# Two-layer encoder with four gated attention branches over 256 tokens

A Trainium2 kernel in Tile, and a series of changes to it. Each change is traced through the code, then its result is given.

Each layer is a list of units (projections, gates, branch outputs, output projection) cut into subs, 640 over both layers, and every sub consumes one 1024-column weight tile. A weight tile is loaded four subs ahead by `dma_w` and split two subs ahead into float32r high and low halves, and three matmuls per product accumulate into a `ps_main` tile. The last sub of a unit evicts its PSUM tile through the Vector and Scalar engines; only the first unit of layer 0 is held until `j == 11`. Block moves of a transposition wait in `post`, one closure per sub, and the attention stages wait in `side`, one entry per sub, so both are interleaved with the projections. The framework adds the semaphores from the order of accesses in the code, and pools with fixed slot counts per tag bound what can be live.

## The inputs

The reference program's inputs, by name, type and shape:

~~~text
x: float32 [1, 256, 2048]
norm_g: float32 [2, 2048]
w_in: float32 [2, 2048, 16384]
gate_b: float32 [2, 4, 2048]
a_sink: float32 [2, 4]
b_rpb: float32 [2, 4, 15, 31]
d_q_norm: float32 [2, 128]
d_k_norm: float32 [2, 128]
w_branch: float32 [2, 4, 512, 2048]
w_out: float32 [2, 2048, 2048]
final_norm_g: float32 [2048]
~~~

## The kernel

This version passes the check below.

~~~python
from contextlib import ExitStack
import numpy as np
import concourse.bass as bass
import concourse.tile as tile
from concourse import mybir
from concourse._compat import with_exitstack
F32 = mybir.dt.float32
F32R = mybir.dt.float32r
BF16 = mybir.dt.bfloat16
AF = mybir.ActivationFunctionType
ALU = mybir.AluOpType
AX = mybir.AxisListType
PSUM = bass.MemoryType.PSUM
P = 128
SEQ = 256
D = 2048
KT = D // P
DEPTH = 2
HD = 128
GRID_W = 64
ROWS = SEQ // GRID_W
EPS = 1e-6
SCALE = HD ** -0.5
NEG = -1e30
NSUB = 640
OFF = {"aq": 0, "ak": 512, "av": 768, "az": 1024, "bq": 1536, "bk": 2048, "bv": 2560, "bz": 3072,
       "cq": 3584, "ck": 5120, "cv": 5632, "cz": 6144, "dq": 6656, "dk": 7168, "dv": 7424, "dz": 7680,
       "g": 8192}
BR = "ABCD"
TOK = (np.arange(SEQ) % 64) * 4 + np.arange(SEQ) // 64
DPERM = np.r_[0:32, 64:96, 32:64, 96:128]
def unit_list(layer):
    u = []
    def proj(*names):
        u.extend(("M", n, 0) for n in names)
    def gates(x):
        for n in range(4):
            u.append(("G", x, n))
            u.append(("R", x, n))
    proj("ck", "cv", "cq0", "cq1", "cq2", "cz")
    proj("akdk", "avdv", "aq", "az")
    gates("C")
    proj("dq", "dz")
    gates("A")
    proj("bk", "bv", "bq", "bz")
    gates("D")
    gates("B")
    for n in range(4):
        u.append(("P", "o", n))
    return u
def unit_subs(kind):
    return 2 if kind == "R" else 8
def sub_list(layer):
    subs = [(ui, si) for ui, (kind, _, _) in enumerate(unit_list(layer)) for si in range(unit_subs(kind))]
    if layer == 0:
        subs.remove((1, 0))
        subs.insert(1, (1, 0))
    return subs
@with_exitstack
def encoder_kernel(ctx: ExitStack, tc: tile.TileContext, a: dict, out: bass.AP):
    nc = tc.nc
    LD = 4
    LS = 2
    NBUSY = 10
    const = ctx.enter_context(tc.tile_pool(name="const", bufs=1))
    per = ctx.enter_context(tc.tile_pool(name="per", bufs=1))
    stp = ctx.enter_context(tc.tile_pool(name="stp", bufs=13))
    wpool = ctx.enter_context(tc.tile_pool(name="wpool", bufs=4))
    wk = ctx.enter_context(tc.tile_pool(name="wk", bufs=2))
    sm = ctx.enter_context(tc.tile_pool(name="sm", bufs=3))
    ps_main = ctx.enter_context(tc.tile_pool(name="ps_main", bufs=2, space=PSUM))
    ps_sc = ctx.enter_context(tc.tile_pool(name="ps_sc", bufs=2, space=PSUM))
    ps_tp = ctx.enter_context(tc.tile_pool(name="ps_tp", bufs=2, space=PSUM))
    uid = [0]
    def nm(s):
        uid[0] += 1
        return f"{s}_{uid[0]}"
    def st(dt=F32):
        return stp.tile([P, 4, SEQ], dt, tag="st", name=nm("st"))
    def f32(ap):
        return ap.bitcast(F32)
    raw_q = {}
    wstate = {}
    def hold(t, after):
        if after is not None:
            nc.gpsimd.tensor_copy(t[:, 0:1], after)
    def dma_w(j, after=None):
        if j < NSUB:
            t = wpool.tile([P, 1024], F32, tag="raw", name=nm("raw"))
            hold(t, after)
            nc.sync.dma_start(t, a["w"][j])
            raw_q[j] = t
    def split_w(j):
        if j < NSUB:
            raw = raw_q.pop(j)
            hi = wpool.tile([P, 1024], F32R, tag="whi", name=nm("whi"), bufs=3)
            lo = wpool.tile([P, 1024], F32R, tag="wlo", name=nm("wlo"), bufs=3)
            for c in (slice(0, 512), slice(512, 1024)) if j == 0 else (slice(0, 1024),):
                last = halves(raw[:, c], hi[:, c], lo[:, c])
            wstate[j] = (hi, lo)
            return last
        return None
    NV = DEPTH * (KT + 4)
    x0 = st().rearrange("p a b -> p (a b)")[:, 0:NV + 2 * SEQ]
    vec = const.tile([P, NV], F32, name="vec")
    xT = {0: x0[:, NV:].rearrange("p (k t) -> p k t", k=2)}
    xm = [per.tile([P, 2, 512], F32, name=f"xm{n}") for n in range(4)]
    def dma_x(i, after=None):
        if 0 < i < 8:
            xT[i] = st()[:, 0:2, :]
            hold(xT[i][:, 0, :], after)
            nc.sync.dma_start(xT[i], a["x"][:, 2 * i:2 * i + 2, :])
    nc.sync.dma_start(x0, a["x0"])
    raw_q[0] = wpool.tile([P, 1024], F32, tag="raw", name=nm("raw"))
    for q in range(2):
        c = slice(q * 512, (q + 1) * 512)
        nc.sync.dma_start(raw_q[0][:, c], a["w"][0][:, c])
    dma_w(1, x0[:, 0:1])
    dma_x(1, raw_q[0][:, 0:1])
    dma_w(2, raw_q[0][:, 512:513])
    dma_x(2, raw_q[1][:, 0:1])
    dma_w(3, xT[1][:, 0, 0:1])
    assert LD == 4
    ones = const.tile([P, P], F32, name="ones")
    nc.vector.memset(ones, 1.0)
    warm = const.tile([P, 1], F32, name="warm")
    zero = const.tile([P, 1], F32, name="zero")
    def sqrt_table(col):
        nc.scalar.activation(warm, col, AF.Sqrt)
        nc.vector.tensor_scalar(zero, warm, -1.0, None, ALU.is_lt)
    sqrt_table(ones[:, 0:1])
    busy = ps_sc.tile([P, 512], F32, tag="sc", name=nm("busy"))
    for i in range(NBUSY):
        nc.tensor.matmul(busy[:, 0:P], ones, ones, start=True, stop=True)
    nc.vector.tensor_copy(vec, x0[:, 0:NV])
    g_sb = vec[:, 0:DEPTH * KT].rearrange("p (l k) -> p l k", l=DEPTH)
    sink = vec[:, DEPTH * KT:].rearrange("p (l h) -> p l h", l=DEPTH)
    nsink = const.tile([P, DEPTH, 4], F32, name="nsink")
    nc.vector.tensor_scalar(nsink, sink, -1.0, None, ALU.mult)
    tab = const.tile([P, 640], F32, name="tab")
    ident = tab[:, 0:128]
    cos1, sin1 = (tab[:, c:c + 256].rearrange("p (b d) -> p b d", b=2) for c in (128, 384))
    msk = const.tile([P, 1664], BF16, name="msk")
    cmask = msk[:, 0:1024].rearrange("p (b m) -> p b m", b=2)
    amask = msk[:, 1024:1536].rearrange("p (b m) -> p b m", b=2)
    bmask = msk[:, 1536:1664].rearrange("p (b m) -> p b m", b=2)
    def squares(ss, n, blk):
        s = wk.tile([P, 512], F32, tag="t2", name=nm("sq"))
        nc.scalar.activation(s, xm[n][:, blk, :], AF.Square, accum_out=ss[:, blk, n:n + 1])
        return s
    def rsqrt(v, n, tag):
        s = sm.tile([P, n], F32, tag="rs" + tag, name=nm("rs"))
        y = sm.tile([P, n], F32, tag="ry" + tag, name=nm("ry"))
        nc.scalar.activation(s, v, AF.Sqrt, bias=zero)
        nc.vector.reciprocal(y, s)
        nc.vector.scalar_tensor_tensor(s, y, -0.5, y, op0=ALU.mult, op1=ALU.mult)
        nc.vector.tensor_tensor(s, s, v, op=ALU.mult)
        nc.vector.scalar_tensor_tensor(y, s, 1.5, y, op0=ALU.add, op1=ALU.mult)
        return y
    hs = {}
    def h_tile(n):
        hs[n] = per.tile([P, 2, 4, SEQ], F32R, tag=f"h{n}", name=nm("h"))
        return hs[n]
    def h_split(layer, kt, x):
        t = hs[kt // 4][:, :, kt % 4, :]
        g = g_sb[:, layer, kt:kt + 1] if layer else x0[:, kt:kt + 1]
        halves(x, t[:, 0, :], t[:, 1, :], g)
    def mm3(o, ah, al, bh, bl, start, stop):
        nc.tensor.matmul(o, ah, bh, start=start, stop=False)
        nc.tensor.matmul(o, ah, bl, start=False, stop=False)
        nc.tensor.matmul(o, al, bh, start=False, stop=stop)
    def mm_m(outs, hi, lo, sh, sl, kt0, nk, lo_last=False):
        h3 = hi.rearrange("p (k m) -> p k m", k=2)
        l3 = lo.rearrange("p (k m) -> p k m", k=2)
        for k in range(2 if lo_last else 0):
            kt = kt0 + k
            for a, b in ((sh, h3), (sl, h3), (sh, l3)):
                for blk, o in outs:
                    nc.tensor.matmul(o, a(kt)[:, blk * P:(blk + 1) * P], b[:, k, :],
                                     start=kt == 0 and a is sh and b is h3, stop=kt == nk - 1 and b is l3)
        for k in range(0 if lo_last else 2):
            kt = kt0 + k
            for blk, o in outs:
                s = slice(blk * P, (blk + 1) * P)
                mm3(o, sh(kt)[:, s], sl(kt)[:, s], h3[:, k, :], l3[:, k, :], kt == 0, kt == nk - 1)
    S = {}
    def layer_stats(layer, ss):
        t = sm.tile([P, 2, 2], F32, tag="ssp", name=nm("ssp"))
        v = sm.tile([P, 2], F32, tag="ssv", name=nm("ssv"))
        nc.vector.tensor_tensor(t, ss[:, :, 0:2], ss[:, :, 2:4], op=ALU.add)
        nc.vector.tensor_tensor(v, t[:, :, 0], t[:, :, 1], op=ALU.add)
        nc.vector.tensor_scalar(v, v, 1.0 / D, EPS, ALU.mult, ALU.add)
        S["rc"] = rsqrt(v, 2, "x")
        ev = sm.tile([P, 2], F32, tag="ev", name=nm("ev"))
        nc.vector.tensor_scalar(ev, v, EPS, None, ALU.mult)
        S["ev"] = ev
        S["rcq"] = sm.tile([P, 2], F32, tag="rcq", name=nm("rcq"))
        nc.vector.tensor_scalar(S["rcq"], S["rc"], SCALE, None, ALU.mult)
    def d_tables(layer, w):
        t = wk.tile([P, 2, 2, 2, HD], F32, tag="u", name=nm("dx"), bufs=1)
        nc.sync.dma_start(t[:, 0].rearrange("p t b d -> p (t b d)"), a["tabx"])
        g = t[:, 1, 0, 0, :]
        nc.sync.dma_start(g, a["dn"][layer, w].partition_broadcast(P))
        o = sm.tile([P, 2, 2, HD], F32, tag="dt", name=nm("dt"), bufs=1)
        for i, c, c2, n in ((0, 0, 0, HD), (1, 0, 64, 64), (1, 64, 0, 64)):
            nc.vector.tensor_tensor(o[:, i, :, c:c + n], t[:, 0, i, :, c:c + n],
                                    g[:, c2:c2 + n].unsqueeze(1).to_broadcast([P, 2, n]), op=ALU.mult)
        S["dt"] = o[:, 0], o[:, 1]
    def rope(ps, dst, blk, cos, sin, scale=None):
        n = ps.shape[-1]
        t = wk.tile([P, 512], F32, tag="t1", name=nm("t1"), bufs=1)[:, 0:n]
        u, o, t3 = (y.rearrange("p (h d) -> p h d", d=HD) for y in (ps, dst, t))
        def mul(out, x, tb, c, w):
            y = tb[:, blk, c:c + w].unsqueeze(1).to_broadcast([P, n // HD, w])
            if scale is None:
                nc.vector.tensor_tensor(out, x, y, op=ALU.mult)
            else:
                nc.vector.scalar_tensor_tensor(out, x, scale, y, op0=ALU.mult, op1=ALU.mult)
        mul(o, u, cos, 0, HD)
        for c in (0, 64):
            mul(t3[:, :, c:c + 64], u[:, :, 64 - c:128 - c], sin, c, 64)
        nc.vector.tensor_tensor(dst, dst, t, op=ALU.add)
    def halves(u, hi, lo, scale=None):
        if scale is None:
            return (nc.scalar.activation(hi, u, AF.Copy),
                    nc.vector.tensor_tensor(lo, u, f32(hi), op=ALU.subtract))
        return (nc.scalar.activation(hi, u, AF.Copy, scale=scale),
                nc.vector.scalar_tensor_tensor(lo, u, scale, f32(hi), op0=ALU.mult, op1=ALU.subtract))
    def ev_v(ps, key):
        S[key] = [vview(st(F32R)), vview(st(F32R))]
        for blk in range(2):
            hi, lo = (t[:, blk, :] for t in S[key])
            halves(ps[:, blk, :], hi, lo, S["rc"][:, blk:blk + 1])
    def vview(t):
        return t.rearrange("p a b -> p (a b)").rearrange("p (k m) -> p k m", k=2)
    def turn(u, dst, post, done=None, step=3):
        n = u.shape[-1]
        t = wk.tile([P, 2, 512], F32, tag="T", name=nm("T"), bufs=1)[:, :, 0:n]
        x = t.rearrange("p b (h d) -> p h b d", d=HD)
        y = dst.rearrange("p h (b t) -> p h b t", b=2)
        moves = [(c, a) for c in range(0, P, 32) for a in range(0, P, 32)]
        def f(k):
            if k == 0:
                nc.vector.transpose(t, u)
            for c, a in moves[k * step:(k + 1) * step]:
                nc.scalar.activation(y[c:c + 32, :, :, a:a + 32], x[a:a + 32, :, :, c:c + 32], AF.Copy)
            if (k + 1) * step >= len(moves) and done:
                done()
        post.extend(lambda k=k: f(k) for k in range(-(-len(moves) // step)))
    def turn_split(u, tmp, hi, lo, post, step=3):
        t = tmp.rearrange("p (h t) -> p h t", t=SEQ)
        turn(u, t, post, lambda: halves(t, hi, lo), step)
    def k_pair(x, u, tmp, post, step=3):
        t = st(F32R)
        S[x + "kh"], S[x + "kl"] = t[:, 0:2, :], t[:, 2:4, :]
        turn_split(u, tmp, S[x + "kh"], S[x + "kl"], post, step)
    def ev_M(layer, name, ps, post):
        rc = [S["rcq" if name[1] == "q" and name[0] != "d" else "rc"][:, blk:blk + 1] for blk in range(2)]
        x, kind = name[0].upper(), name[1]
        if kind == "v":
            ev_v(ps, {"avdv": "avdv", "bv": "Bv", "cv": "Cv"}[name])
            if x == "B":
                b_mask()
            return
        u = wk.tile([P, 2, 512], F32, tag="u", name=nm("u"), bufs=1)
        key = x + name[1:]
        for blk in range(2):
            p, o = ps[:, blk, :], u[:, blk, :]
            if kind == "z":
                s = wk.tile([P, 512], F32, tag="t2", name=nm("zs"))
                nc.scalar.activation(s, p, AF.Sigmoid, scale=rc[blk])
                nc.vector.scalar_tensor_tensor(o, p, rc[blk], s, op0=ALU.mult, op1=ALU.mult)
            elif x == "B":
                nc.scalar.activation(o, p, AF.Copy, scale=rc[blk])
            elif x == "C" or name == "aq":
                rope(p, o, blk, cos1, sin1, rc[blk])
            elif name == "akdk":
                rope(p[:, 0:256], o[:, 0:256], blk, cos1, sin1, rc[blk])
                d_squares(p[:, 256:512], 4, blk)
                if blk == 0:
                    S["dku"] = per.tile([P, 2, 256], F32, tag="dku", name=nm("dku"))
                rope(p[:, 256:512], S["dku"][:, blk, :], blk, *S["dt"])
            else:
                d_squares(p, 0, blk)
                rope(p, o, blk, *S["dt"])
        if name == "akdk":
            k_pair("A", u[:, :, 0:256], u[:, 0, :], post)
        elif x == "C" or kind == "z":
            S[key] = st()
            turn(u, S[key], post)
        else:
            S[key + "h"], S[key + "l"] = st(F32R), st(F32R)
            if x == "D":
                d_norms()
                k_pair("D", S["dku"], S["dku"].rearrange("p b m -> p (b m)"), post, 4)
            turn_split(u, u.rearrange("p b m -> p (b m)"), S[key + "h"], S[key + "l"], post, 4 if x == "D" else 3)
    def turned(n=4):
        return wk.tile([P, 4, SEQ], F32, tag="T", name=nm("T"), bufs=1)[:, 0:n, :]
    def d_squares(p, c, blk):
        n = p.shape[-1] // HD
        if c == 4 and blk == 0:
            S["dv"] = sm.tile([P, 2, 6], F32, tag="dv", name=nm("dv"))
        s = wk.tile([P, 512], F32, tag="t2", name=nm("dsq"))[:, 0:n * HD]
        nc.scalar.activation(s, p, AF.Square)
        nc.vector.tensor_reduce(S["dv"][:, blk, c:c + n], s.rearrange("p (h d) -> p h d", d=HD), axis=AX.X, op=ALU.add)
    def d_norms():
        dv = S["dv"]
        for blk in range(2):
            nc.vector.tensor_scalar(dv[:, blk, :], dv[:, blk, :], 1.0 / HD, S["ev"][:, blk:blk + 1], ALU.mult, ALU.add)
        f = rsqrt(dv.rearrange("p b h -> p (b h)"), 12, "d").rearrange("p (b h) -> p b h", b=2)
        fq = sm.tile([P, 2, 4], F32, tag="fq", name=nm("fq"))
        nc.vector.tensor_scalar(fq, f[:, :, 0:4], SCALE, None, ALU.mult)
        S["fq"] = fq
        for blk in range(2):
            for h in range(2):
                k = S["dku"][:, blk, h * HD:(h + 1) * HD]
                nc.vector.tensor_scalar(k, k, f[:, blk, 4 + h:5 + h], None, ALU.mult)
    def head_v(x, h):
        if x == "A":
            return S["avdv"], (h // 2) * HD
        if x == "D":
            return S["avdv"], 256 + (h // 2) * HD
        return S[x + "v"], h * HD
    def attn_slots(x, layer):
        items = [(h, blk) for h in range(4) for blk in range(2)]
        I = {}
        H = {}
        def s1(t):
            h, blk = items[t]
            qs = slice(blk * P, (blk + 1) * P)
            sc = ps_sc.tile([P, 512], F32, tag="sc", name=nm("sc"))
            if x == "C":
                kt = S["Ck"][:, h, :]
                nc.tensor.matmul(sc[:, 0:SEQ], S["Cq0"][:, h, qs], kt, start=True, stop=True)
                nc.tensor.matmul(sc[:, 256:384], S["Cq1"][:, h, qs], kt[:, qs], start=True, stop=True)
                nc.tensor.matmul(sc[:, 384:512], S["Cq2"][:, h, qs], kt[:, qs], start=True, stop=True)
            else:
                kv = h // 2 if x in "AD" else h
                mm3(sc[:, 0:SEQ], S[x + "qh"][:, h, qs], S[x + "ql"][:, h, qs], S[x + "kh"][:, kv, :],
                    S[x + "kl"][:, kv, :], True, True)
            I[t] = {"sc": sc}
        def s2(t):
            h, blk = items[t]
            it = I[t]
            n = 512 if x == "C" else SEQ
            sc = it["sc"]
            mx = sm.tile([P, 1], F32, tag="mx", name=nm("mx"))
            ng = sm.tile([P, 1], F32, tag="ng", name=nm("ng"))
            den = sm.tile([P, 1], F32, tag="den", name=nm("den"))
            p = wk.tile([P, 512], F32, tag="p", name=nm("p"), bufs=3)
            if x == "D":
                f = S["fq"][:, blk, h:h + 1]
                nc.vector.tensor_reduce(mx, sc[:, 0:n], axis=AX.X, op=ALU.max)
                nc.vector.tensor_scalar(ng, mx, -1.0, f, ALU.mult, ALU.mult)
                nc.scalar.activation(p[:, 0:n], sc[:, 0:n], AF.Exp, bias=ng, scale=f, accum_out=den)
            else:
                if x == "A":
                    m = amask[:, blk, :]
                elif x == "C":
                    m = cmask[:, blk, :]
                else:
                    m = S[f"bias{blk}"][:, h, :]
                if x == "B":
                    nc.vector.tensor_tensor_reduce(
                        out=p[:, 0:n].rearrange("p (j m) -> p j m", j=4), in0=sc[:, 0:n].rearrange("p (j m) -> p j m", j=4),
                        in1=m.rearrange("p (m j) -> p j m", j=4), op0=ALU.add, op1=ALU.max, scale=1.0, scalar=-3e38,
                        accum_out=mx)
                else:
                    nc.vector.tensor_tensor_reduce(out=p[:, 0:n], in0=sc[:, 0:n], in1=m, op0=ALU.add, op1=ALU.max,
                                                   scale=1.0, scalar=-3e38, accum_out=mx)
                if x == "A":
                    nc.vector.tensor_scalar(ng, mx, -1.0, nsink[:, layer, h:h + 1], ALU.mult, ALU.min)
                else:
                    nc.vector.tensor_scalar(ng, mx, -1.0, None, ALU.mult)
                nc.scalar.activation(p[:, 0:n], p[:, 0:n], AF.Exp, bias=ng, scale=1.0, accum_out=den)
            if x == "A":
                es = sm.tile([P, 1], F32, tag="es", name=nm("es"))
                nc.scalar.activation(es, sink[:, layer, h:h + 1], AF.Exp, bias=ng, scale=1.0)
                it["es"] = es
            it["p"], it["den"] = p, den
        def s3(t):
            h, blk = items[t]
            it = I[t]
            p, den = it["p"], it["den"]
            if x == "A":
                nc.vector.tensor_tensor(den, den, it["es"], op=ALU.add)
            if x == "C":
                own = p[:, blk * P:(blk + 1) * P]
                nc.vector.tensor_tensor(p[:, 256:384], p[:, 256:384], p[:, 384:512], op=ALU.add)
                nc.vector.tensor_tensor(own, own, p[:, 256:384], op=ALU.add)
            rd = sm.tile([P, 1], F32, tag="rd", name=nm("rd"))
            nc.vector.reciprocal(rd, den)
            nc.vector.tensor_scalar(p[:, 0:SEQ], p[:, 0:SEQ], rd, None, ALU.mult)
        def s4(t):
            h, blk = items[t]
            it = I.pop(t)
            if blk == 0:
                H[h] = ps_tp.tile([P, 2, SEQ], F32, tag="tp", name=nm("tp"))
            for k in range(2):
                nc.tensor.transpose(H[h][:, k, blk * P:(blk + 1) * P], it["p"][:, k * P:(k + 1) * P], ident)
        def s5(h):
            hi = wk.tile([P, 2, SEQ], F32R, tag="pth", name=nm("pth"))
            lo = wk.tile([P, 2, SEQ], F32R, tag="ptl", name=nm("ptl"))
            halves(H.pop(h), hi, lo)
            H[h] = hi, lo
        def s6(h):
            (vh, vl), vo = head_v(x, h)
            vs = slice(vo, vo + HD)
            y = ps_tp.tile([P, SEQ], F32, tag="tp", name=nm("y"))
            ph, pl = H.pop(h)
            for k in range(2):
                mm3(y, vh[:, k, vs], vl[:, k, vs], ph[:, k, :], pl[:, k, :], k == 0, k == 1)
            H[h] = y
        def s7(h):
            if h == 0:
                S[x + "yh"] = st(F32R)
                S[x + "yl"] = st(F32R)
            yz = wk.tile([P, SEQ], F32, tag="yz", name=nm("yz"), bufs=1)
            nc.vector.tensor_tensor(yz, H.pop(h), S[x + "z"][:, h, :], op=ALU.mult)
            halves(yz, S[x + "yh"][:, h, :], S[x + "yl"][:, h, :])
        n = len(items)
        slots = []
        for t in range(n + 7):
            ops = []
            for lag, fn in ((3, s4), (2, s3), (1, s2), (0, s1)):
                if 0 <= t - lag < n:
                    ops.append((fn, t - lag))
            for lag, fn in ((6, s7), (5, s6), (4, s5)):
                i = t - lag
                if 0 <= i < n and items[i][1] == 1:
                    ops.append((fn, items[i][0]))
            slots.append(ops)
        return slots
    def b_bias(layer):
        for blk in range(2):
            t = st()
            S[f"bias{blk}"] = t
            for jl in range(2):
                j = 2 * blk + jl
                for r in range(ROWS):
                    src = bass.AP(a["rpb"].tensor, ((layer * ROWS + r) * GRID_W + j) * 16 * 127 + 63 - j,
                                  [[4 * 16 * 127 - 4, 16], [127, 16], [1, GRID_W]])
                    p0 = jl * 64 + r * 16
                    nc.sync.dma_start(t[p0:p0 + 16].rearrange("p a b -> p (a b)").rearrange("p (a b) -> p a b", a=16), src)
    def b_mask():
        for blk in range(2):
            t = S[f"bias{blk}"].rearrange("p a b -> p (a b)").rearrange("p (a b) -> p a b", a=16)
            nc.vector.tensor_tensor(t, t, bmask[:, blk, :].unsqueeze(1).to_broadcast([P, 16, GRID_W]), op=ALU.add)
    def ev_gate(layer, x, n, ps):
        b = BR.index(x)
        gb = S.pop("gb")
        G = wk.tile([P, 2, 512], F32, tag="G", name=nm("G"), bufs=1)
        for blk in range(2):
            nc.vector.scalar_tensor_tensor(G[:, blk, :], ps[:, blk, :], S["rc"][:, blk:blk + 1], gb,
                                           op0=ALU.mult, op1=ALU.add)
        nc.scalar.activation(G, G, AF.Sigmoid)
        S["G"] = G
    def ev_branch(x, n, ps, post):
        G = S.pop("G")
        if x == "C":
            S[f"m{n}"] = per.tile([P, 2, 512], F32, tag=f"m{n}", name=nm("m"))
        m = S[f"m{n}"]
        for blk in range(2):
            o = m if x == "C" else G
            nc.vector.tensor_tensor(o[:, blk, :], ps[:, blk, :], G[:, blk, :], op=ALU.mult)
        if x != "C":
            nc.vector.tensor_tensor(m, m, G, op=ALU.add)
        if x == "B":
            S[f"mh{n}"], S[f"ml{n}"] = st(F32R), st(F32R)
            turn_split(m, m.rearrange("p b m -> p (b m)"), S[f"mh{n}"], S[f"ml{n}"], post, 6)
    def ev_out(n, ps, post):
        nc.vector.tensor_tensor(xm[n], ps, xm[n], op=ALU.add)
        for blk in range(2):
            s = squares(F["ss"], n, blk)
        if n == 0:
            sqrt_table(s[:, 0:1])
        h_tile(n)
        t = wk.tile([P, 4, SEQ], F32, tag="u", name=nm("u"), bufs=1)
        def split():
            for c in range(4):
                h_split(1, 4 * n + c, t[:, c, :])
        turn(xm[n], t, post, split, 6)
    F = {}
    def new_sums():
        F["ss"] = sm.tile([P, 2, 4], F32, tag="ss", name=nm("ss"))
    def fin_start():
        for h in range(2):
            F[h] = st().rearrange("p a b -> p (a b)")
            nc.sync.dma_start(F[h], a["fg"][0:1, h * 1024:(h + 1) * 1024].partition_broadcast(P))
        F["x"] = {}
    def ev_last(n, blk, ps):
        x = xm[n][:, blk, :]
        ss = F["ss"]
        nc.vector.tensor_tensor(x, ps, x, op=ALU.add)
        s = squares(ss, n, blk)
        if n == 0:
            sqrt_table(s[:, 0:1])
        o = x if n < 3 else wk.tile([P, 512], F32, tag="p", name=nm("xo"), bufs=3)
        nc.vector.scalar_tensor_tensor(o, x, -0.5, F[n // 2][:, (n % 2) * 512:(n % 2 + 1) * 512],
                                       op0=ALU.mult, op1=ALU.mult)
        F["x"][n, blk] = o
        if n == 2:
            t = sm.tile([P, 1], F32, tag=f"sv{blk}", name=nm("sv"), bufs=1)
            F["v", blk] = t
            nc.vector.tensor_tensor(t, ss[:, blk, 0:1], ss[:, blk, 1:2], op=ALU.add)
            nc.vector.tensor_tensor(t, t, ss[:, blk, 2:3], op=ALU.add)
            nc.vector.tensor_scalar(t, t, 1.0 / D, EPS, ALU.mult, ALU.add)
        if n == 3:
            y, v, r = (sm.tile([P, 1], F32, tag=f"f{k}{blk}", name=nm("f"), bufs=1) for k in "yvr")
            nc.scalar.activation(y, ss[:, blk, 3:4], AF.Sqrt, scale=1.0 / D, bias=F["v", blk])
            nc.vector.scalar_tensor_tensor(v, ss[:, blk, 3:4], 1.0 / D, F["v", blk], op0=ALU.mult, op1=ALU.add)
            nc.vector.reciprocal(y, y)
            nc.vector.scalar_tensor_tensor(r, y, v, y, op0=ALU.mult, op1=ALU.mult)
            nc.vector.scalar_tensor_tensor(r, r, -3.0, y, op0=ALU.add, op1=ALU.mult)
            for m in range(4):
                t = F["x"][m, blk]
                if m == 1:
                    nc.scalar.activation(t, t, AF.Copy, scale=r)
                else:
                    nc.vector.tensor_scalar(t, t, r, None, ALU.mult)
                (nc.scalar if m == 1 else nc.sync).dma_start(out[:, blk, m * 512:(m + 1) * 512], t)
    def h_tiles(i):
        if i < 8:
            for c in range(2):
                h_split(0, 2 * i + c, xT[i][:, c, :])
    def dma_xm(n):
        hold(xm[n][:, 0, :], xT[min(n + 5, 7)][:, 0, 0:1])
        nc.sync.dma_start(xm[n], a["xm"][:, :, n * 512:(n + 1) * 512])
    def first_squares(n):
        for blk in range(2):
            squares(F["ss"], n, blk)
    new_sums()
    for n in range(4):
        h_tile(n)
    h_tiles(0)
    split_w(0)
    split_w(1)
    def dma_const(t, name, after):
        hold(t, after)
        nc.sync.dma_start(t, a[name])
    early = {3: lambda: dma_const(tab, "tab", xT[4][:, 0, 0:1]),
             24: lambda: dma_const(msk, "msk", xm[3][:, 0, 0:1]),
             **{4 + n: lambda n=n: dma_xm(n) for n in range(4)},
             **{8 + n: lambda n=n: first_squares(n) for n in range(4)}}
    side = []
    post = []
    late = []
    held = []
    j = 0
    for layer in range(DEPTH):
        final = layer + 1 == DEPTH
        units = unit_list(layer)
        opened = {}
        for ui, si in sub_list(layer):
            kind, name, i = units[ui]
            nsub = unit_subs(kind)
            alone = final and (kind, i) == ("P", 3)
            if si == 0:
                if kind == "G":
                    b = BR.index(name)
                    gb = wk.tile([P, 512], F32, tag="gb", name=nm("gb"), bufs=1)
                    if (layer, name, i) == (0, "C", 0):
                        hold(gb, xm[3][:, 0, 0:1])
                    nc.sync.dma_start(gb, a["gate_b"][layer, b:b + 1, i * 512:(i + 1) * 512].partition_broadcast(P))
                    S["gb"] = gb
                if name == "bk":
                    b_bias(layer)
                if (kind, i) == ("P", 0):
                    new_sums()
                    if final:
                        fin_start()
                ps = ps_main.tile([P, 2, 512], F32, tag="main", name=nm("ps"))
                outs = [(blk, ps[:, blk, :]) for blk in range(2)]
                if alone:
                    outs[1] = 1, ps_main.tile([P, 2, 512], F32, tag="main", name=nm("ps"))[:, 1, :]
                if kind == "R":
                    yh, yl = S[name + "yh"], S[name + "yl"]
                    sh, sl = (lambda k: yh[:, k, :]), (lambda k: yl[:, k, :])
                elif kind == "P":
                    sh, sl = (lambda k, h=h: S[f"m{h}{k // 4}"][:, k % 4, :] for h in "hl")
                else:
                    sh, sl = (lambda k, h=h: hs[k // 4][:, h, k % 4, :] for h in range(2))
                opened[ui] = ps, outs, sh, sl
            ps, outs, sh, sl = opened[ui]
            nk = 2 * nsub
            if (name, si) in (("akdk", 5), ("dq", 5)):
                d_tables(layer, int(name == "akdk"))
            dma_x(j + LD - 1)
            dma_w(j + LD)
            h_tiles(j + LS - 1)
            behind = split_w(j + LS)
            if j in early:
                early[j]()
            if j == 11:
                layer_stats(0, F["ss"])
                ev_M(*held.pop())
            hi, lo = wstate.pop(j)
            half = alone and si >= 5
            mm_m(outs[:1] if half else outs, hi, lo, sh, sl, 2 * si, nk, j < 4)
            if half:
                late.append((hi, lo, si))
            with ExitStack() as order:
                for ins in behind or ():
                    order.enter_context(tc.issue_after(ins.ins))
                for f in post[:1]:
                    f()
                del post[:1]
                if si == nsub - 1:
                    if kind == "M" and "rc" not in S:
                        held.append((layer, name, ps, post))
                    elif kind == "M":
                        ev_M(layer, name, ps, post)
                    elif kind == "G":
                        ev_gate(layer, name, i, ps)
                    elif kind == "R":
                        ev_branch(name, i, ps, post)
                    elif not final:
                        ev_out(i, ps, post)
                        if i == 3:
                            layer_stats(1, F["ss"])
                    else:
                        ev_last(i, 0, outs[0][1])
                        for h, l, s in late:
                            mm_m(outs[1:], h, l, sh, sl, 2 * s, nk)
                        ev_last(i, 1, outs[1][1])
                    if kind == "M" and name[1:] == "z":
                        x = name[0].upper()
                        for s in attn_slots(x, layer):
                            side.append(s)
                            side.append([])
                if side:
                    for fn, arg in side.pop(0):
                        fn(arg)
            j += 1
        assert final or not side
def _tiles(w):
    return w.reshape(-1, 2, P, 512).transpose(0, 2, 1, 3).reshape(-1, P, 1024)
def _columns(name):
    if name in ("akdk", "avdv"):
        parts = [(name[0:2], 0, 256), (name[2:4], 0, 256)]
    elif name[1] == "q" and name[0] == "c":
        parts = [("cq", 512 * int(name[2]), 512)]
    else:
        parts = [(name, 0, 512)]
    cols = []
    for n, o, w in parts:
        c = np.arange(OFF[n] + o, OFF[n] + o + w)
        if n in ("dq", "dk"):
            c = c.reshape(-1, HD)[:, DPERM].reshape(-1)
        cols.append(c)
    return cols
def _weights(w_in, w_branch, w_out):
    out = np.empty((NSUB, P, 1024), w_in.dtype)
    j = 0
    for layer in range(DEPTH):
        wi = w_in[layer]
        tiles = []
        for kind, name, i in unit_list(layer):
            if kind == "M":
                w = np.concatenate([wi[:, c] for c in _columns(name)], 1)
            elif kind == "G":
                o = OFF["g"] + BR.index(name) * D + i * 512
                w = wi[:, o:o + 512]
            elif kind == "R":
                w = w_branch[layer, BR.index(name)][:, i * 512:(i + 1) * 512]
            else:
                w = w_out[layer][:, i * 512:(i + 1) * 512]
            tiles.append(_tiles(w))
        for ui, si in sub_list(layer):
            out[j] = tiles[ui][si]
            j += 1
    assert j == NSUB
    return out
def _cols(v):
    return np.ascontiguousarray(np.moveaxis(v.reshape(*v.shape[:-1], KT, P), -1, 0))
def _constants():
    f = np.float32
    def ang(pos, half):
        inv = np.power(10000.0, -(np.arange(half) / half)).astype(f)
        return pos.astype(f)[:, None] * inv[None, :]
    a1 = ang(TOK, 64)
    ax = np.concatenate([ang(TOK // GRID_W, 32), ang(TOK % GRID_W, 32)], 1)
    c = {}
    for key, an in (("1", a1), ("x", ax)):
        for fn, tb in (("cos", np.tile(np.cos(an), 2)), ("sin", np.concatenate([-np.sin(an), np.sin(an)], 1))):
            c[fn + key] = tb.reshape(2, P, HD).transpose(1, 0, 2).reshape(P, 2 * HD)
    q, k = TOK[:, None], TOK[None, :]
    am = np.where(np.abs(q - k) <= 128, 0.0, NEG)
    g1 = np.where(np.abs(q - k) <= 64, 0.0, NEG)
    g2 = np.where(q % 4 == k % 4, 0.0, NEG)
    g3 = np.where(q % 16 == k % 16, 0.0, NEG)
    cm = np.empty((P, 2, 512))
    bm = np.empty((P, 2, GRID_W))
    col = np.arange(GRID_W)
    for b in range(2):
        s = slice(b * P, (b + 1) * P)
        cm[:, b] = np.concatenate([g1[s], g2[s, s], g3[s, s]], 1)
        start = np.clip(TOK[s] % GRID_W - 8, 0, GRID_W - 16)[:, None]
        bm[:, b] = np.where((col[None] >= start) & (col[None] < start + 16), 0.0, NEG)
    am = am.reshape(2, P, SEQ).transpose(1, 0, 2)
    t = {"tab": [np.eye(P), c["cos1"], c["sin1"]], "tabx": [c["cosx"], c["sinx"]],
         "msk": [cm.reshape(P, -1), am.reshape(P, -1), bm.reshape(P, -1)]}
    dt = {"tab": f, "tabx": f, "msk": mybir.dt.np(BF16)}
    return {n: np.ascontiguousarray(np.concatenate(v, 1).astype(dt[n])) for n, v in t.items()}
def _layout(x, norm_g, w_in, gate_b, a_sink, b_rpb, d_q_norm, d_k_norm, w_branch, w_out, final_norm_g):
    arr = {"w": _weights(w_in, w_branch, w_out)}
    arr["x"] = _cols(x[0][TOK]).transpose(0, 2, 1)
    arr["gate_b"] = gate_b
    arr["fg"] = final_norm_g.reshape(1, D)
    arr["x0"] = np.concatenate([_cols(norm_g).reshape(P, -1), np.broadcast_to(a_sink.reshape(1, -1), (P, DEPTH * 4)),
                                arr["x"][:, 0:2].reshape(P, -1)], 1)
    arr["xm"] = x[0][TOK].reshape(2, P, D).transpose(1, 0, 2)
    arr["dn"] = np.stack([d_q_norm[:, DPERM], d_k_norm[:, DPERM]], 1)[:, :, None]
    pad = np.pad(b_rpb, ((0, 0), (0, 0), (0, 0), (48, 48)), mode="edge")
    rows = np.stack([pad[:, :, 7 - r:11 - r] for r in range(ROWS)], 1)
    arr["rpb"] = np.broadcast_to(rows.reshape(DEPTH, ROWS, 1, 16, 127), (DEPTH, ROWS, GRID_W, 16, 127))
    arr = {n: np.ascontiguousarray(v) for n, v in arr.items()}
    arr.update(_constants())
    return arr
def kernel(**inputs):
    import concourse.bacc as bacc
    from concourse.bass_utils import run_bass_kernel_spmd
    arrays = _layout(**{n: np.asarray(v) for n, v in inputs.items()})
    nc = bacc.Bacc("TRN2", target_bir_lowering=False, num_devices=1)
    a = {n: nc.dram_tensor(n, v.shape, mybir.dt.from_np(v.dtype), kind="ExternalInput").ap()
         for n, v in arrays.items()}
    o = nc.dram_tensor("out", (P, 2, D), F32, kind="ExternalOutput").ap()
    with tile.TileContext(nc) as tc:
        encoder_kernel(tc, a, o)
    r = run_bass_kernel_spmd(nc, [arrays], core_ids=[0])
    res = r.results[0]["out"]
    y = np.empty((1, SEQ, D), res.dtype)
    y[0, TOK] = res.transpose(1, 0, 2).reshape(SEQ, D)
    return y
~~~

## The check

Each version is built for the chip and then run in the instruction-level simulator with its race detector on. The run must end, and the outputs must be finite and agree with the reference within bounds. A version can fail by a data race (a PSUM bank conflict among them), a semaphore race, a deadlock, NaN or inf, wrong values, a read of memory that it has not written, or a refusal by the build. The simulator fills memory that was never written with NaN and refuses most reads of bytes that still belong to an earlier tile. Tile gives a tile its slot at its first write; tiles of one tag take their slots in the order in which the code first writes them, while other ready work may be reordered; a deadlock over slots is found when the kernel is built.

## Change 1, to the kernel above

~~~diff
--- before.py
+++ after.py
@@ -259,9 +259,9 @@
         x, kind = name[0].upper(), name[1]
         if kind == "v":
             ev_v(ps, {"avdv": "avdv", "bv": "Bv", "cv": "Cv"}[name])
-            if x == "B":
-                b_mask()
             return
+        if name == "bq":
+            b_mask()
         u = wk.tile([P, 2, 512], F32, tag="u", name=nm("u"), bufs=1)
         key = x + name[1:]
         for blk in range(2):
~~~

The change moves the call to `b_mask()` in `ev_M` from the eviction of `bv` to the start of the eviction of `bq`. Two things are to be checked: whether `b_mask()` still runs exactly once per layer after `b_bias` has filled both bias tiles, and whether `s2` of branch B reads `S["bias0"]` and `S["bias1"]` only after the mask has been added.

`b_bias` is called at `si == 0` of unit `bk` and fills each bias tile with 2 × 4 DMAs of 16 partitions, 128 in all. `proj("bk", "bv", "bq", "bz")` lists `bq` once per layer. `S` holds `rc` by then, so its last sub calls `ev_M` directly, and kind `q` does not take the `return` for `v`. `b_mask()` therefore runs once per layer, 23 subs after the loads in the code, and its in-place add reads the bytes they write, which is a tracked dependence.

The slots of branch B join `side` in the last sub of `bz`, eight subs after the mask. That sub pops slot 0, which holds only `s1`; `s2` first stands in slot 1, two subs on. It reads `S[f"bias{blk}"][:, h, :]` on the Vector engine, which also runs the add, and the read-after-write gets its wait from the same tracking. Only `b_mask` and `s2` touch the tiles after loading, and their `st` slots are taken by the DMAs, whose place is unchanged.

Verdict: it passes the check.

Result: the version passed the check.

## Change 2, to the kernel above

This one passes the check and is taken as given; a later change starts from it.

~~~diff
--- before.py
+++ after.py
@@ -196,8 +196,10 @@
         S["ev"] = ev
         S["rcq"] = sm.tile([P, 2], F32, tag="rcq", name=nm("rcq"))
         nc.vector.tensor_scalar(S["rcq"], S["rc"], SCALE, None, ALU.mult)
-    def d_tables(layer, w):
+    def d_tables(layer, w, after=None):
         t = wk.tile([P, 2, 2, 2, HD], F32, tag="u", name=nm("dx"), bufs=1)
+        hold(t[:, 0, 0, 0, :], after)
+        hold(t[:, 1, 0, 0, :], after)
         nc.sync.dma_start(t[:, 0].rearrange("p t b d -> p (t b d)"), a["tabx"])
         g = t[:, 1, 0, 0, :]
         nc.sync.dma_start(g, a["dn"][layer, w].partition_broadcast(P))
~~~

## Change 3, to the kernel above

~~~diff
--- before.py
+++ after.py
@@ -250,10 +250,10 @@
     def turn_split(u, tmp, hi, lo, post, step=3):
         t = tmp.rearrange("p (h t) -> p h t", t=SEQ)
         turn(u, t, post, lambda: halves(t, hi, lo), step)
-    def k_pair(x, u, tmp, post, step=3):
+    def k_pair(x, u, tmp, post):
         t = st(F32R)
         S[x + "kh"], S[x + "kl"] = t[:, 0:2, :], t[:, 2:4, :]
-        turn_split(u, tmp, S[x + "kh"], S[x + "kl"], post, step)
+        turn_split(u, tmp, S[x + "kh"], S[x + "kl"], post)
     def ev_M(layer, name, ps, post):
         rc = [S["rcq" if name[1] == "q" and name[0] != "d" else "rc"][:, blk:blk + 1] for blk in range(2)]
         x, kind = name[0].upper(), name[1]
@@ -292,8 +292,8 @@
             S[key + "h"], S[key + "l"] = st(F32R), st(F32R)
             if x == "D":
                 d_norms()
-                k_pair("D", S["dku"], S["dku"].rearrange("p b m -> p (b m)"), post, 4)
-            turn_split(u, u.rearrange("p b m -> p (b m)"), S[key + "h"], S[key + "l"], post, 4 if x == "D" else 3)
+                k_pair("D", S["dku"], S["dku"].rearrange("p b m -> p (b m)"), post)
+            turn_split(u, u.rearrange("p b m -> p (b m)"), S[key + "h"], S[key + "l"], post)
     def turned(n=4):
         return wk.tile([P, 4, SEQ], F32, tag="T", name=nm("T"), bufs=1)[:, 0:n, :]
     def d_squares(p, c, blk):
~~~

The change drops the step of 4 in `k_pair` and `turn_split` for branch D, so both queue their block moves in `post` at the default step of 3. Two things are to be checked: whether every closure that `dq` queues has run before `dz` takes the single `u` slot, and whether `S["Dqh"]` and `S["Dql"]` are written before `s1` of branch D reads them.

`turn` has 16 block moves. At step 3 they become six closures, so `k_pair` and `turn_split` of `dq` queue 12, where step 4 queued 8. Each sub pops one closure before its eviction, and `dz` has eight subs. When `ev_M` of `dz` starts, the six for the keys and two for the queries have run. Four remain, and they still use the `u` tile of `dq`, so the first write of `dz` to its own `u` has to wait for them. They do not need that tile, so this alone is a delay.

`S["Dqh"]` and `S["Dql"]` are written only by `halves` in the twelfth closure, four subs after `dz` ends. In the last sub of `dz`, `attn_slots` fills `side`, which the earlier branches have emptied, and `side.pop(0)` runs `s1(0)` at once. Its first matmul reads `S["Dqh"]` before the code has written it, so no dependence makes it wait. The `st` tile has no slot of its own yet, and the matmul reads bytes of an earlier `st` tile. On a chip the scores would be wrong too.

Verdict: it reads memory that it has not written, or goes out of bounds.

Result: the version read memory that it had not written, or went out of bounds.

~~~text
RuntimeError: Attempt to read data for sbuf tensor st_660_3316 (id: 624) accessed memory that's potentially conflicting with
  - st_93_548 (line 79, id: 106)
~~~

## Change 4, on top of change 2

~~~diff
--- before.py
+++ after.py
@@ -27,24 +27,17 @@
        "cq": 3584, "ck": 5120, "cv": 5632, "cz": 6144, "dq": 6656, "dk": 7168, "dv": 7424, "dz": 7680,
        "g": 8192}
 BR = "ABCD"
+SPREAD = {"A": (1, 1), "B": (1, 1), "C": (1, 2), "D": (1, 1)}
 TOK = (np.arange(SEQ) % 64) * 4 + np.arange(SEQ) // 64
 DPERM = np.r_[0:32, 64:96, 32:64, 96:128]
 def unit_list(layer):
     u = []
-    def proj(*names):
-        u.extend(("M", n, 0) for n in names)
-    def gates(x):
-        for n in range(4):
-            u.append(("G", x, n))
-            u.append(("R", x, n))
-    proj("ck", "cv", "cq0", "cq1", "cq2", "cz")
-    proj("akdk", "avdv", "aq", "az")
-    gates("C")
-    proj("dq", "dz")
-    gates("A")
-    proj("bk", "bv", "bq", "bz")
-    gates("D")
-    gates("B")
+    for name in ("avdv akdk aq az cv ck dq A0 dz A1 cq0 A2 cq1 A3 cq2 D0 cz D1 bv D2 D3 "
+                 "bk C0 bq bz C1 C2 C3 B0 B1 B2 B3").split():
+        if name[0].isupper():
+            u.extend((kind, name[0], int(name[1])) for kind in "GR")
+        else:
+            u.append(("M", name, 0))
     for n in range(4):
         u.append(("P", "o", n))
     return u
@@ -64,7 +57,7 @@
     NBUSY = 10
     const = ctx.enter_context(tc.tile_pool(name="const", bufs=1))
     per = ctx.enter_context(tc.tile_pool(name="per", bufs=1))
-    stp = ctx.enter_context(tc.tile_pool(name="stp", bufs=13))
+    stp = ctx.enter_context(tc.tile_pool(name="stp", bufs=14))
     wpool = ctx.enter_context(tc.tile_pool(name="wpool", bufs=4))
     wk = ctx.enter_context(tc.tile_pool(name="wk", bufs=2))
     sm = ctx.enter_context(tc.tile_pool(name="sm", bufs=3))
@@ -261,9 +254,9 @@
         x, kind = name[0].upper(), name[1]
         if kind == "v":
             ev_v(ps, {"avdv": "avdv", "bv": "Bv", "cv": "Cv"}[name])
-            if x == "B":
-                b_mask()
             return
+        if name == "bq":
+            b_mask()
         u = wk.tile([P, 2, 512], F32, tag="u", name=nm("u"), bufs=1)
         key = x + name[1:]
         for blk in range(2):
@@ -459,13 +452,13 @@
         S["G"] = G
     def ev_branch(x, n, ps, post):
         G = S.pop("G")
-        if x == "C":
+        if x == "A":
             S[f"m{n}"] = per.tile([P, 2, 512], F32, tag=f"m{n}", name=nm("m"))
         m = S[f"m{n}"]
         for blk in range(2):
-            o = m if x == "C" else G
+            o = m if x == "A" else G
             nc.vector.tensor_tensor(o[:, blk, :], ps[:, blk, :], G[:, blk, :], op=ALU.mult)
-        if x != "C":
+        if x != "A":
             nc.vector.tensor_tensor(m, m, G, op=ALU.add)
         if x == "B":
             S[f"mh{n}"], S[f"ml{n}"] = st(F32R), st(F32R)
@@ -477,11 +470,11 @@
         if n == 0:
             sqrt_table(s[:, 0:1])
         h_tile(n)
-        t = wk.tile([P, 4, SEQ], F32, tag="u", name=nm("u"), bufs=1)
+        t = turned()
         def split():
             for c in range(4):
                 h_split(1, 4 * n + c, t[:, c, :])
-        turn(xm[n], t, post, split, 6)
+        turn(xm[n], t, post, split)
     F = {}
     def new_sums():
         F["ss"] = sm.tile([P, 2, 4], F32, tag="ss", name=nm("ss"))
@@ -561,7 +554,7 @@
                 if kind == "G":
                     b = BR.index(name)
                     gb = wk.tile([P, 512], F32, tag="gb", name=nm("gb"), bufs=1)
-                    if (layer, name, i) == (0, "C", 0):
+                    if (layer, name, i) == (0, "A", 0):
                         hold(gb, xm[3][:, 0, 0:1])
                     nc.sync.dma_start(gb, a["gate_b"][layer, b:b + 1, i * 512:(i + 1) * 512].partition_broadcast(P))
                     S["gb"] = gb
@@ -586,7 +579,7 @@
             ps, outs, sh, sl = opened[ui]
             nk = 2 * nsub
             if (name, si) in (("akdk", 5), ("dq", 5)):
-                d_tables(layer, int(name == "akdk"))
+                d_tables(layer, int(name == "akdk"), None if layer or name == "dq" else xm[3][:, 0, 0:1])
             dma_x(j + LD - 1)
             dma_w(j + LD)
             h_tiles(j + LS - 1)
@@ -627,9 +620,9 @@
                         ev_last(i, 1, outs[1][1])
                     if kind == "M" and name[1:] == "z":
                         x = name[0].upper()
-                        for s in attn_slots(x, layer):
+                        for k, s in enumerate(attn_slots(x, layer)):
                             side.append(s)
-                            side.append([])
+                            side.extend([] for _ in range(SPREAD[x][k % 2]))
                 if side:
                     for fn, arg in side.pop(0):
                         fn(arg)
~~~

The change reorders the units, spaces attention slots by `SPREAD`, sets `stp` to 14, moves `b_mask()` to `bq`, holds the first `d_tables`, and makes `ev_out` turn into a `turned()` tile at the default step. Two things are to be checked: whether `hs[3]` is split before layer 1's `avdv` reads it, and whether the tiles that `turned()` and `turn` take from tag `T` can coexist as their accesses require.

At the default step `turn` cuts 16 moves into six closures, popped one per sub after that sub's matmuls. `ev_out(3)` queues its six in the last sub of layer 0, with `post` otherwise empty. The sixth, which calls `split`, is popped in sub 5 of layer 1's `avdv`, and `hs[3]` holds kt 12 to 15, read in subs 6 and 7. The code order there is right.

`turned()` and `turn` both take tag `T`, which has `bufs=1`. In the first closure of `ev_out(0)`, `nc.vector.transpose(t, u)` is the first write of the tile from `turn`, which takes the only slot. The following `nc.scalar.activation` copies from it into the `turned()` tile, whose first write needs a `T` slot too. That slot returns only when all 16 copies have read the first tile, and each copy writes the second. Two tiles must coexist on one slot, so neither advances.

`split` then never fills `hs[0]`, layer 1's `avdv` matmuls stall, and the three `whi` and four `raw` slots behind them stay held.

Verdict: it deadlocks.

Result: the version deadlocked.

~~~text
DeadlockException: Deadlock detected!
Tile gb_1869_9550 (needed by I-9551, InstDMACopy from kernel.py::559) is waiting for a slot of tag 'gb' of pool 'wk' (bufs=1); all of that tag's slots are held by gb_1802_9159.
Tile T_1404_7151 (needed by I-7173, InstActivation from kernel.py::241) is waiting for a slot of tag 'T' of pool 'wk' (bufs=1); all of that tag's slots are held by T_1405_7152.
Tile whi_1507_7728 (needed by I-7730, InstActivation from kernel.py::220) is waiting for a slot of tag 'whi' of pool 'wpool' (bufs=3); all of that tag's slots are held by whi_1486_7645, whi_1489_7663, whi_1504_7706.
Tile raw_1512_7768 (needed by I-7769, InstDMACopy from kernel.py::84) is waiting for a slot of tag 'raw' of pool 'wpool' (bufs=4); all of that tag's slots are held by raw_1488_7661, raw_1503_7704, raw_1506_7726, raw_1509_7747.
[cut]
~~~

## Change 5, on top of change 1

~~~diff
--- before.py
+++ after.py
@@ -27,24 +27,17 @@
        "cq": 3584, "ck": 5120, "cv": 5632, "cz": 6144, "dq": 6656, "dk": 7168, "dv": 7424, "dz": 7680,
        "g": 8192}
 BR = "ABCD"
+SPREAD = {"A": (1, 1), "B": (1, 1), "C": (1, 2), "D": (1, 1)}
 TOK = (np.arange(SEQ) % 64) * 4 + np.arange(SEQ) // 64
 DPERM = np.r_[0:32, 64:96, 32:64, 96:128]
 def unit_list(layer):
     u = []
-    def proj(*names):
-        u.extend(("M", n, 0) for n in names)
-    def gates(x):
-        for n in range(4):
-            u.append(("G", x, n))
-            u.append(("R", x, n))
-    proj("ck", "cv", "cq0", "cq1", "cq2", "cz")
-    proj("akdk", "avdv", "aq", "az")
-    gates("C")
-    proj("dq", "dz")
-    gates("A")
-    proj("bk", "bv", "bq", "bz")
-    gates("D")
-    gates("B")
+    for name in ("avdv akdk aq az cv ck dq A0 dz A1 cq0 A2 cq1 A3 cq2 D0 cz D1 bv D2 D3 "
+                 "bk C0 bq bz C1 C2 C3 B0 B1 B2 B3").split():
+        if name[0].isupper():
+            u.extend((kind, name[0], int(name[1])) for kind in "GR")
+        else:
+            u.append(("M", name, 0))
     for n in range(4):
         u.append(("P", "o", n))
     return u
@@ -64,7 +57,7 @@
     NBUSY = 10
     const = ctx.enter_context(tc.tile_pool(name="const", bufs=1))
     per = ctx.enter_context(tc.tile_pool(name="per", bufs=1))
-    stp = ctx.enter_context(tc.tile_pool(name="stp", bufs=13))
+    stp = ctx.enter_context(tc.tile_pool(name="stp", bufs=14))
     wpool = ctx.enter_context(tc.tile_pool(name="wpool", bufs=4))
     wk = ctx.enter_context(tc.tile_pool(name="wk", bufs=2))
     sm = ctx.enter_context(tc.tile_pool(name="sm", bufs=3))
@@ -196,8 +189,10 @@
         S["ev"] = ev
         S["rcq"] = sm.tile([P, 2], F32, tag="rcq", name=nm("rcq"))
         nc.vector.tensor_scalar(S["rcq"], S["rc"], SCALE, None, ALU.mult)
-    def d_tables(layer, w):
+    def d_tables(layer, w, after=None):
         t = wk.tile([P, 2, 2, 2, HD], F32, tag="u", name=nm("dx"), bufs=1)
+        hold(t[:, 0, 0, 0, :], after)
+        hold(t[:, 1, 0, 0, :], after)
         nc.sync.dma_start(t[:, 0].rearrange("p t b d -> p (t b d)"), a["tabx"])
         g = t[:, 1, 0, 0, :]
         nc.sync.dma_start(g, a["dn"][layer, w].partition_broadcast(P))
@@ -457,13 +452,13 @@
         S["G"] = G
     def ev_branch(x, n, ps, post):
         G = S.pop("G")
-        if x == "C":
+        if x == "A":
             S[f"m{n}"] = per.tile([P, 2, 512], F32, tag=f"m{n}", name=nm("m"))
         m = S[f"m{n}"]
         for blk in range(2):
-            o = m if x == "C" else G
+            o = m if x == "A" else G
             nc.vector.tensor_tensor(o[:, blk, :], ps[:, blk, :], G[:, blk, :], op=ALU.mult)
-        if x != "C":
+        if x != "A":
             nc.vector.tensor_tensor(m, m, G, op=ALU.add)
         if x == "B":
             S[f"mh{n}"], S[f"ml{n}"] = st(F32R), st(F32R)
@@ -559,7 +554,7 @@
                 if kind == "G":
                     b = BR.index(name)
                     gb = wk.tile([P, 512], F32, tag="gb", name=nm("gb"), bufs=1)
-                    if (layer, name, i) == (0, "C", 0):
+                    if (layer, name, i) == (0, "A", 0):
                         hold(gb, xm[3][:, 0, 0:1])
                     nc.sync.dma_start(gb, a["gate_b"][layer, b:b + 1, i * 512:(i + 1) * 512].partition_broadcast(P))
                     S["gb"] = gb
@@ -584,7 +579,7 @@
             ps, outs, sh, sl = opened[ui]
             nk = 2 * nsub
             if (name, si) in (("akdk", 5), ("dq", 5)):
-                d_tables(layer, int(name == "akdk"))
+                d_tables(layer, int(name == "akdk"), None if layer or name == "dq" else xm[3][:, 0, 0:1])
             dma_x(j + LD - 1)
             dma_w(j + LD)
             h_tiles(j + LS - 1)
@@ -625,9 +620,9 @@
                         ev_last(i, 1, outs[1][1])
                     if kind == "M" and name[1:] == "z":
                         x = name[0].upper()
-                        for s in attn_slots(x, layer):
+                        for k, s in enumerate(attn_slots(x, layer)):
                             side.append(s)
-                            side.append([])
+                            side.extend([] for _ in range(SPREAD[x][k % 2]))
                 if side:
                     for fn, arg in side.pop(0):
                         fn(arg)
~~~

The change interleaves projections with gate and branch units in a new order, spaces attention slots by `SPREAD`, starts `m{n}` at branch A, raises `stp` to 14 buffers, and adds holds to `d_tables`. Two things are to be checked: whether `s7` has written all heads of `yh` and `yl` before each branch's first R unit reads them, and whether the `st` tiles live together fit the 14 slots.

Counted in subs of a layer, `az`, `dz`, `cz` and `bz` end at 31, 73, 145 and 217, each with `side` empty. `s7` of head 3 is in slot 13. One empty entry per slot puts it 26 subs later: 57 for A, 99 for D, 243 for B. For C the gaps alternate 1 and 2, so slot 13 is entry 32, sub 177. The first R units start at 64 (A), 136 (D), 256 (B) and 200 (C), each after its last `s7`. A also precedes D, C and B for every `n`, so `m{n}` is written before it is added to.

At sub 87 `s7(0)` of D writes `Dyh` and `Dyl` beside `avdv` 2, `Cv` 2, `Ck` 1, `Ay` 2, the D keys 1, `Dq` 2 and `Dz` 1: 13 tiles. C's `s7(0)` at 162 makes 11, `Bv` one sub later 13, B's `s7(0)` at 231 makes 13, and the `mh`, `ml`, `F` and `By` tiles make 12. Slots go out in code order, and counted in that order 14 leave at least one free. With `stp` at 56 KiB the pools total 207.5 KiB of about 208.

Verdict: it passes the check.

Result: the version passed the check.

## Change 6, on top of change 5

~~~diff
--- before.py
+++ after.py
@@ -57,7 +57,7 @@
     NBUSY = 10
     const = ctx.enter_context(tc.tile_pool(name="const", bufs=1))
     per = ctx.enter_context(tc.tile_pool(name="per", bufs=1))
-    stp = ctx.enter_context(tc.tile_pool(name="stp", bufs=14))
+    stp = ctx.enter_context(tc.tile_pool(name="stp", bufs=13))
     wpool = ctx.enter_context(tc.tile_pool(name="wpool", bufs=4))
     wk = ctx.enter_context(tc.tile_pool(name="wk", bufs=2))
     sm = ctx.enter_context(tc.tile_pool(name="sm", bufs=3))
~~~

The change lowers the buffer count of pool `stp` from 14 to 13 and leaves the unit order and everything else as they are. Two things are to be checked: whether at most 13 `st` tiles must be live when `s7` of branch B first writes `S["Byh"]` and `S["Byl"]`, and whether no write awaiting an `st` slot stands ahead of the access that frees it.

`bz` ends at sub 217 of a layer, and `s7(0)` of B stands in slot 7, popped 14 subs later at 231. The `st` tiles accessed in or after that sub are `Cyh` and `Cyl` (read until the R unit of C3), `Bv` 2, the bias tiles 2, `Bkh` and `Bkl`, `Bqh` and `Bql`, and `Bz` 1: eleven. `S["Byh"]` and `S["Byl"]` make 13, all of the slots.

Just as full is `s7(0)` of D at sub 87: `avdv` 2, `Cv` 2, `Ck` 1, `Ay` 2, the D keys 1, `Dq` 2, `Dz` 1 and the new `Dy` 2 are 13. In both slots the list places `s1` before `s7`, so the last reads of the branch's keys and queries stand ahead of the write. At sub 163 `Bv` also reaches 13 if `Ck` and the three `Cq` tiles are counted, and their last read is `s1(7)` at 162. Counting only tiles with accesses later in the code, the peak is 11, when `Dz` is first written at 74, when `Cq0` is first written at 92 and again when `Bz` is first written at 218. `st` slots are given out in code order, so every write finds its freeing accesses ahead of it.

Verdict: it passes the check.

Result: the version passed the check.
